# Reordering of attention-tail, out-projection and first feed-forward-block work across the Pool, PE, ACT and DVE instruction streams

A Trainium2 kernel in raw Bass, reviewed for correctness before it was run.

## The reference

~~~python
import jax, jax.numpy as jnp
from jax import lax
import numpy as np
D_MODEL = 1024
BATCH = 1
SEQ = 1024
DEPTH = 1
CHUNK = 64
PLE_DIM = 256
EPS = 1e-6
LRU_WIDTH = D_MODEL // 2
LRU_BLOCKS = 8
LRU_BLOCK = LRU_WIDTH // LRU_BLOCKS
CONV_WIDTH = 4
LRU_C = 8.0
N_Q_HEADS = 8
N_KV_HEADS = 2
HEAD_DIM = 64
Q_GROUP = N_Q_HEADS // N_KV_HEADS
WINDOW = 128
WINDOW_CHUNKS = WINDOW // CHUNK
ATTN_WIDTH = N_Q_HEADS * HEAD_DIM
KV_WIDTH = N_KV_HEADS * HEAD_DIM
MIX_WIDTH = LRU_WIDTH + ATTN_WIDTH
IN_WIDTH = 2 * LRU_WIDTH + ATTN_WIDTH + 2 * KV_WIDTH
D_FF = 4 * D_MODEL
NEG_INF = -1e30
kernel_name = "hymba_rglru_swa_sink_alibi_block"
def rmsnorm(x, g):
    xf = x.astype(jnp.float32)
    y = xf * lax.rsqrt(jnp.mean(xf * xf, axis=-1, keepdims=True) + EPS)
    return (y * g.astype(jnp.float32)).astype(x.dtype)
def causal_depthwise_conv(x, w, b):
    s = x.shape[1]
    xp = jnp.pad(x, ((0, 0), (CONV_WIDTH - 1, 0), (0, 0)))
    out = b
    for k in range(CONV_WIDTH):
        out = out + xp[:, k:k + s] * w[k]
    return out
def _lin_rec_combine(e1, e2):
    a1, b1 = e1
    a2, b2 = e2
    return a1 * a2, a2 * b1 + b2
def rg_lru(x, w_a, b_a, w_i, b_i, lam):
    bsz, s, _ = x.shape
    xb = x.reshape(bsz, s, LRU_BLOCKS, LRU_BLOCK)
    r = jax.nn.sigmoid((jnp.einsum('bsnc,ncd->bsnd', xb, w_a).reshape(bsz, s, LRU_WIDTH) + b_a).astype(jnp.float32))
    ig = jax.nn.sigmoid((jnp.einsum('bsnc,ncd->bsnd', xb, w_i).reshape(bsz, s, LRU_WIDTH) + b_i).astype(jnp.float32))
    log_a = LRU_C * r * jax.nn.log_sigmoid(lam.astype(jnp.float32))
    a = jnp.exp(log_a)
    mult = jnp.sqrt(-jnp.expm1(2.0 * log_a))
    bterm = mult * (ig * x.astype(jnp.float32))
    _, h = lax.associative_scan(_lin_rec_combine, (a, bterm), axis=1)
    return h.astype(x.dtype)
def alibi_slopes(n_heads):
    return jnp.power(2.0, -8.0 * jnp.arange(1, n_heads + 1, dtype=jnp.float32) / n_heads)
def chunk_window_attention(q, k, v, sinks):
    bsz, s = q.shape[:2]
    nc = s // CHUNK
    pad = (WINDOW_CHUNKS - 1) * CHUNK
    kw = WINDOW_CHUNKS * CHUNK
    qc = q.reshape(bsz, nc, CHUNK, N_KV_HEADS, Q_GROUP, HEAD_DIM)
    kp = jnp.pad(k, ((0, 0), (pad, 0), (0, 0), (0, 0))).reshape(bsz, nc + WINDOW_CHUNKS - 1, CHUNK, N_KV_HEADS, HEAD_DIM)
    vp = jnp.pad(v, ((0, 0), (pad, 0), (0, 0), (0, 0))).reshape(bsz, nc + WINDOW_CHUNKS - 1, CHUNK, N_KV_HEADS, HEAD_DIM)
    kb = jnp.concatenate([kp[:, w:w + nc] for w in range(WINDOW_CHUNKS)], axis=2)
    vb = jnp.concatenate([vp[:, w:w + nc] for w in range(WINDOW_CHUNKS)], axis=2)
    scores = jnp.einsum('bcqhgd,bckhd->bhgcqk', qc, kb,
                        preferred_element_type=jnp.float32) * (HEAD_DIM ** -0.5)
    qi = jnp.arange(CHUNK)
    kj = jnp.arange(kw)
    dist = jnp.abs(pad + qi[:, None] - kj[None, :]).astype(jnp.float32)
    slopes = alibi_slopes(N_Q_HEADS).reshape(N_KV_HEADS, Q_GROUP)
    bias = -slopes[:, :, None, None, None] * dist[None, None, None]
    key_pos = jnp.arange(nc)[:, None] * CHUNK - pad + kj[None, :]
    valid = (key_pos >= 0)[None, None, None, :, None, :]
    scores = jnp.where(valid, scores + bias[None], NEG_INF)
    sink = jnp.broadcast_to(sinks.astype(jnp.float32).reshape(1, N_KV_HEADS, Q_GROUP, 1, 1, 1),
                            scores.shape[:-1] + (1,))
    probs = jax.nn.softmax(jnp.concatenate([scores, sink], axis=-1), axis=-1)[..., :kw]
    out = jnp.einsum('bhgcqk,bckhd->bcqhgd', probs.astype(v.dtype), vb)
    return out.reshape(bsz, s, ATTN_WIDTH)
def setup_inputs(seed: int = 0) -> dict:
    key = jax.random.key(seed)
    ks = jax.random.split(key, 24)
    f32 = jnp.float32
    def nrm(k, shape, scale):
        return jax.random.normal(k, shape, f32) * scale
    def gain(k, shape):
        return 1.0 + 0.05 * jax.random.normal(k, shape, f32)
    a0 = jax.random.uniform(ks[10], (DEPTH, LRU_WIDTH), f32, 0.9, 0.999)
    base = a0 ** (1.0 / LRU_C)
    lam = jnp.log(base) - jnp.log1p(-base)
    return {
        "x": nrm(ks[0], (BATCH, SEQ, D_MODEL), 1.0),
        "p": nrm(ks[1], (DEPTH, BATCH, SEQ, PLE_DIM), 1.0),
        "g_mix": gain(ks[2], (DEPTH, D_MODEL)),
        "w_in": nrm(ks[3], (DEPTH, D_MODEL, IN_WIDTH), D_MODEL ** -0.5),
        "w_conv": nrm(ks[4], (DEPTH, CONV_WIDTH, LRU_WIDTH), CONV_WIDTH ** -0.5),
        "b_conv": nrm(ks[5], (DEPTH, LRU_WIDTH), 0.02),
        "w_lru_a": nrm(ks[6], (DEPTH, LRU_BLOCKS, LRU_BLOCK, LRU_BLOCK), LRU_BLOCK ** -0.5),
        "b_lru_a": nrm(ks[7], (DEPTH, LRU_WIDTH), 0.02),
        "w_lru_i": nrm(ks[8], (DEPTH, LRU_BLOCKS, LRU_BLOCK, LRU_BLOCK), LRU_BLOCK ** -0.5),
        "b_lru_i": nrm(ks[9], (DEPTH, LRU_WIDTH), 0.02),
        "lru_lambda": lam,
        "sinks": nrm(ks[11], (DEPTH, N_Q_HEADS), 0.5),
        "g_lru_out": gain(ks[12], (DEPTH, LRU_WIDTH)),
        "g_attn_out": gain(ks[13], (DEPTH, ATTN_WIDTH)),
        "w_out": nrm(ks[14], (DEPTH, MIX_WIDTH, D_MODEL), MIX_WIDTH ** -0.5),
        "g_ffn": gain(ks[15], (DEPTH, D_MODEL)),
        "w_ff1": nrm(ks[16], (DEPTH, D_MODEL, D_FF), D_MODEL ** -0.5),
        "w_ff2": nrm(ks[17], (DEPTH, D_FF, D_MODEL), D_FF ** -0.5),
        "g_ple": gain(ks[18], (DEPTH, D_MODEL)),
        "w_ple_gate": nrm(ks[19], (DEPTH, D_MODEL, D_MODEL), D_MODEL ** -0.5),
        "w_ple_proj": nrm(ks[20], (DEPTH, PLE_DIM, D_MODEL), PLE_DIM ** -0.5),
        "g_final": gain(ks[21], (D_MODEL,)),
    }
def reference(x, p, g_mix, w_in, w_conv, b_conv, w_lru_a, b_lru_a, w_lru_i, b_lru_i,
              lru_lambda, sinks, g_lru_out, g_attn_out, w_out, g_ffn, w_ff1, w_ff2,
              g_ple, w_ple_gate, w_ple_proj, g_final):
    bsz, s, _ = x.shape
    o1 = LRU_WIDTH
    o2 = 2 * LRU_WIDTH
    o3 = o2 + ATTN_WIDTH
    o4 = o3 + KV_WIDTH
    for i in range(DEPTH):
        h = rmsnorm(x, g_mix[i])
        z = h @ w_in[i]
        lx, lg = z[..., :o1], z[..., o1:o2]
        q = z[..., o2:o3].reshape(bsz, s, N_Q_HEADS, HEAD_DIM)
        k = z[..., o3:o4].reshape(bsz, s, N_KV_HEADS, HEAD_DIM)
        v = z[..., o4:].reshape(bsz, s, N_KV_HEADS, HEAD_DIM)
        lx = causal_depthwise_conv(lx, w_conv[i], b_conv[i])
        y_lru = rg_lru(lx, w_lru_a[i], b_lru_a[i], w_lru_i[i], b_lru_i[i], lru_lambda[i])
        y_lru = rmsnorm(y_lru * jax.nn.gelu(lg), g_lru_out[i])
        y_att = rmsnorm(chunk_window_attention(q, k, v, sinks[i]), g_attn_out[i])
        x = x + jnp.concatenate([y_lru, y_att], axis=-1) @ w_out[i]
        h = rmsnorm(x, g_ffn[i])
        x = x + jnp.square(jax.nn.relu(h @ w_ff1[i])) @ w_ff2[i]
        gate = jax.nn.sigmoid(rmsnorm(x, g_ple[i]) @ w_ple_gate[i])
        x = x + gate * (p[i] @ w_ple_proj[i])
    return rmsnorm(x, g_final)
_drawn_inputs = setup_inputs
def setup_inputs(seed=0):
    import zlib
    import numpy as np
    out = dict(_drawn_inputs(seed))
    spreads = {}
    factors = {'b_lru_a': 21.369, 'b_lru_i': 8.0, 'g_ple': 25.929}
    for name, (base, spread) in spreads.items():
        noise = np.random.default_rng([zlib.crc32(name.encode()), seed]).standard_normal(out[name].shape)
        drawn = base * np.exp(spread * noise) if base else spread * noise
        out[name] = __import__('jax').numpy.asarray(drawn.astype(out[name].dtype))
    for name, factor in factors.items():
        out[name] = (out[name] * factor).astype(out[name].dtype)
    return out
~~~

## The kernel before

This version passed the check below.

Parts that the change does not touch are left out, as marked.

~~~python
from contextlib import ExitStack
import numpy as np
import concourse.bass as bass
from concourse import mybir
F32 = mybir.dt.float32
F32R = mybir.dt.float32r
ALU = mybir.AluOpType
ACT = mybir.ActivationFunctionType
AX = mybir.AxisListType
P = 128
SEQ = 1024
D = 1024
KD = D // P
HALF = SEQ // 2
LRU = D // 2
LT = LRU // P
ATT = D // 2
HD = 64
NQ, NKV = 8, 2
CHUNK = 64
KVW = NKV * HD
IN_W = 2 * LRU + ATT + 2 * KVW
FF = 4 * D
PLE = 256
EPS = 1e-6
NEG_INF = -1e30
UNITS = SEQ // (2 * CHUNK)
PAD = CHUNK
PIECE = 2048
HP = PIECE // 2
QP = HP // 2
STAGES = 4
IN_PIECES = IN_W // 256
OUT_PIECES = 4
FF_BLOCK = 256
FF_BLOCKS = FF // FF_BLOCK
GATE_PIECES = D // 256
PARTS = ((0, HALF), (HALF, HALF // 2), (HALF + HALF // 2, HALF // 2))
LAST = len(PARTS) - 1
FF_FIRST = IN_PIECES + OUT_PIECES
GATE_FIRST = FF_FIRST + 2
IN_GROUPS = 4 * IN_PIECES
L_GROUPS = 16
A_GROUPS = 16
L0 = IN_GROUPS
A0 = L0 + L_GROUPS
MAIN_GROUPS = A0 + A_GROUPS
IN_BANKS = 4
OUT_BANKS = 3
A_BANKS = (1, 2, 0, 3)
FIRST_FF = (1, 2, 0, 3)
GATE_AT = [5, 9, 13, 17]
H_MIX, H_LRU, H_ATT, H_PLE = 0, 16, 24, 32
SS_MIX, SS_LRU, SS_ATT, SS_FFN, SS_PLE, SS_FIN = 0, 2, 4, 6, 8, 10
SQ_TILES = [8, 8, 4, 4, 4, 4, 8, 8, 8, 8] + [12, 4, 4]
SQ_BY = [sum(SQ_TILES[:n + 1]) for n in range(len(SQ_TILES))]
RING = 2
GATE_TOKENS = (PARTS[0], (HALF, HALF), PARTS[1], PARTS[2])
CELLS = [(m, t) for t in (0, 1) for m in range(4)] + [(m, 0) for m in range(4, KD)] + [
    (m, t) for t in (2, 3) for m in range(4, KD)]
LATE_CELLS = [c for c in CELLS if c[1] > 0]
GATE_BANKS = (0, 1, 5, 6)
SP_STORES, ACT_STORES = (slice(0, 2), slice(4, 6)), (slice(2, 4), slice(6, 8))
POOL_OUT, DVE_OUT = (6, 7), range(6)
RING_FREE = 2
PRODUCTS = 7
VEC = {}
# ... lines 68 to 71 left out
NVEC = sum(v.stop - v.start for v in VEC.values())
def build(nc, x, p, vectors, gates_w, w_in, w_out, w_ff1, w_ff2, w_ple_gate, w_ple_proj, alibi, out):
    ctx = ExitStack()
    with ctx:
        KB = 1024
# ... lines 77 to 79 left out
        def sem(name):
            return ctx.enter_context(nc.semaphore(name))
        XT, HH, HL, WH, WL, ST = 0, 32 * KB, 64 * KB, 96 * KB, 112 * KB, 128 * KB
        T, Y, G, Q = 144 * KB, 160 * KB, 176 * KB, 192 * KB
        KV = 208 * KB
# ... lines 85 to 154 left out
        bank = [ctx.enter_context(nc.psum_tensor(f"bank{i}", [P, HALF], F32)) for i in range(8)]
# ... lines 156 to 270 left out
        def _(sp):
# ... lines 272 to 303 left out
            def load_w1(b):
                for h in range(2):
                    sp.dma_start(w_raw[:, FF_FIRST % 2, h * HP:(h + 1) * HP], w_ff1[b, h]).then_inc(w1_in, 16)
            def load_w2(b):
                sp.wait_ge(ff2_done, 16 * b)
                for h in range(2):
                    sp.dma_start(w_raw[:, (FF_FIRST + 1) % 2, h * HP:(h + 1) * HP], w_ff2[b, h]).then_inc(w2_in, 16)
            sp.wait_ge(ff1_done, 4)
            load_w1(1)
# ... lines 313 to 340 left out
        def _(pool):
# ... lines 342 to 345 left out
            pool.affine_select(out=ident[:, :], in_=ident[:, :], compare_op=ALU.not_equal, fill=1.0,
                               base=0, pattern=[[-1, P]], channel_multiplier=1).then_inc(consts, 1)
            def low(s):
                n = s // 2
                pool.wait_ge(w_high, s + 1)
# ... lines 351 to 353 left out
            def sums(n, ring, total):
                for i in range(SQ_TILES[n]):
                    add_square(pool, n, i, ring, total)
            def probs(u):
                pool.wait_ge(den_done, u + 1)
                e = prob[:, u % 2, :].rearrange("p (b k) -> p b k", k=P)
                pool.tensor_tensor(e, e, den[:, u % 2, :].unsqueeze(2).to_broadcast([P, 8, P]),
                                   ALU.mult).then_inc(p_ready, 1)
            pool.wait_ge(w_split, 1)
            low(1)
            for i in range(2, KD):
                add_square(pool, SS_MIX + 1, i, sq, acc)
            low(2)
            low(3)
            pool.wait_ge(gw_high, 1)
            pool.tensor_tensor(gw_lo[:, :, :, :], gate_w[:, :, :, :], gw_hi[:, :, :, :], ALU.subtract
                               ).then_inc(gw_split, 1)
            def gate_input_low(j):
                if j >= 1:
                    pool.wait_ge(gates_done, 4 * j)
                for hf in range(2):
                    pool.wait_ge(gx_high, 2 * j + hf + 1)
                    pool.tensor_tensor(gx_lo[:, half(hf)], yl(j)[:, half(hf)], gx_hi[:, half(hf)], ALU.subtract
                                       ).then_inc(gx_low, 1)
            for n in range(2, IN_PIECES):
                low(2 * n)
                low(2 * n + 1)
                if n - 2 < LT:
                    gate_input_low(n - 2)
                if n == 5:
                    sums(SS_LRU, sq, acc)
                    sums(SS_LRU + 1, sq, acc)
            low(2 * 7)
            low(2 * 7 + 1)
            probs(0)
            probs(1)
            low(2 * 8)
            low(2 * 8 + 1)
            for u in range(2, UNITS):
                if u == 6:
                    low(2 * 9)
                    low(2 * 9 + 1)
                probs(u)
            low(2 * 10)
            low(2 * 10 + 1)
            sums(SS_FFN, sq, acc)
            def w1_low(b):
                done = 4 * b - 4
                a11, a21, a12, a22 = (w1_quarter(w_raw, q) for q in range(4))
                s1, s2, s4 = (s_raw[:, i] for i in range(3))
                pool.wait_ge(w1_in, 32 * b)
                pool.tensor_tensor(s1, a21, a22, ALU.add).then_inc(s_made, 1)
                pool.wait_ge(s_made, done + 1)
                pool.tensor_tensor(s2, s1, a11, ALU.subtract).then_inc(s_made, 1)
                pool.tensor_tensor(a21, a11, a21, ALU.subtract).then_inc(s_made, 1)
                pool.wait_ge(s_made, done + 3)
                pool.tensor_tensor(s4, a12, s2, ALU.subtract).then_inc(s_made, 1)
# ... lines 411 to 415 left out
            def w2_low(b):
                for h in range(2):
                    o = slice(h * HP, (h + 1) * HP)
                    pool.wait_ge(w2_high, 2 * b + (h - 1))
                    pool.tensor_tensor(w_lo[:, (FF_FIRST + 1) % 2, o], w_raw[:, (FF_FIRST + 1) % 2, o],
                                       w_hi[:, (FF_FIRST + 1) % 2, o], ALU.subtract).then_inc(w2_split, 1)
            low(2 * FF_FIRST + 3)
            pool.wait_ge(w_split, 2 * FF_FIRST + 4)
            w1_low(1)
            w2_low(1)
# ... lines 426 to 430 left out
            sums(SS_PLE, sq2, acc2)
            low(2 * GATE_FIRST)
            low(2 * GATE_FIRST + 1)
            low(2 * (GATE_FIRST + 1))
            low(2 * (GATE_FIRST + 1) + 1)
            sums(SS_PLE + 1, sq2, acc2)
            def final_add(q):
# ... lines 438 to 455 left out
        def _(pe):
# ... lines 457 to 460 left out
            def group(g, n, kt, m, hf, k_h, h_first, ready, middle=None):
# ... lines 462 to 466 left out
                for k in range(kt):
                    if ready and k == 0:
                        pe.wait_ge(w_split, 2 * n + 1)
                    if ready and k == kt // 2:
                        pe.wait_ge(w_split, 2 * n + 2)
                    if h_first is not None:
# ... lines 473 to 524 left out
            def scores(u):
                pe.wait_ge(main_free, IN_GROUPS - (0 if u >= UNITS // 2 else 2))
                if u >= 1:
                    pe.wait_ge(s_read, 2 * u)
# ... lines 529 to 540 left out
            def turn_p(u):
                pe.wait_ge(p_ready, u + 1)
                for g in range(NKV):
                    if u >= 1:
                        pe.wait_ge(pt0_read if g == 0 else pt1_read, u)
                    else:
                        pe.wait_ge(vt_read, 4)
                    for i in range(4):
                        last = pe.transpose(bank[6 + g][:, i * P:(i + 1) * P],
                                            prob[:, u % 2, (4 * g + i) * P:(4 * g + i + 1) * P], ident[:, :])
                    last.then_inc(pt_done, 1)
            def values(u):
                pe.wait_ge(pt0_read, u + 1)
                pe.wait_ge(pt1_read, u + 1)
                if u >= 1:
                    pe.wait_ge(o_read, u)
# ... lines 557 to 571 left out
            for g in range(4, IN_GROUPS):
# ... lines 573 to 581 left out
                if 21 <= g < 25:
                    turn_v(g - 21)
            for u in range(UNITS):
                if u == UNITS - 2:
                    pe.wait_ge(s_read, 2 * UNITS)
                    sum_rows(SS_ATT, acc, 4)
                for i in range(2):
                    g = 2 * u + i
                    n, hf, m = g // 8, (g % 8) // 4, g % 4
                    group(L0 + g, IN_PIECES + n, LT, m, hf, 0, H_LRU + 4 * hf if n == 0 and m == 0 else None,
                          g % 8 == 0)
                    if i == 0:
                        turn_p(u)
                        if u + 2 < UNITS:
                            scores(u + 2)
                values(u)
            for g in range(A_GROUPS):
                hf, n, m = g // 8, (g % 8) // 4, g % 4
                if g == 3:
                    pe.wait_ge(o_read, UNITS)
                group(A0 + g, IN_PIECES + 2 + n, LT, m, hf, LT, H_ATT + 4 * hf if n == 0 and m == 0 else None,
                      hf == 0 and m == 0)
                if g == 1:
                    sum_rows(SS_ATT + 1, acc, 5)
                if g == 8:
                    sum_rows(SS_FFN, acc, 7)
            n1, n2 = FF_FIRST % 2, (FF_FIRST + 1) % 2
            def product(b, i):
                o = bank[(0, 1, 3, 2, 3, 0, 2)[i]][:, :]
# ... lines 611 to 619 left out
                for k in range(LT):
                    last = passes(o, whi[:, k, :], wlo[:, k, :], hh[:, k, :], hl[:, k, :], i < 4 and k == 0, k == LT - 1,
                                  i >= 4)
                last.then_inc(prod_done, 1)
# ... lines 624 to 633 left out
                            last = passes(o, w_hi[:, n2, c:c + P], w_lo[:, n2, c:c + P], hh, hl, k == 0, k == 1)
                        last.then_inc(ff2_done, 1)
            pe.sem_inc(relu_done, 4)
            pe.sem_inc(y_added, 4)
            pe.wait_ge(rms_done, SS_ATT + 2)
            pe.wait_ge(w_split, 2 * (FF_FIRST + 1))
            for hf in range(2):
                for m in range(2):
                    pe.wait_ge(relu_done, 2 * hf + m + 1)
                pe.wait_ge(main_free, A0 + (14, 16)[hf])
                for k, m in [(k, m) for k in range(KD) for m in range(2)]:
                    if m == 0:
                        pe.wait_ge(ffn_ready, KD * hf + k + 1)
                    c = k * 256 + m * P
                    last = passes(bank[FIRST_FF[2 * hf + m]][:, :], w_hi[:, n1, c:c + P], w_lo[:, n1, c:c + P],
                                  h_hi[:, k, half(hf)], h_lo[:, k, half(hf)], k == 0, k == KD - 1)
                    if k == KD - 1:
                        last.then_inc(ff1_done, 1)
                    if hf == 0 and m == 1 and k == 2:
                        sum_rows(SS_FFN + 1, acc, 7)
            pe.wait_ge(rms_done, SS_FFN + 2)
            pe.wait_ge(w_split, 2 * (FF_FIRST + 2))
            ff2(0)
            pe.wait_ge(relu_done, 4 + 4)
            for i in range(PRODUCTS):
                if i in (1, 2, 3, 6):
                    pe.wait_ge(t_ready[(0, 2, 1, 3, 0, 0, 4)[i]], LT)
                product(1, i)
            pe.wait_ge(w2_split, 2)
            ff2(1)
            with pe.Fori(2, FF_BLOCKS) as b:
                for i in range(PRODUCTS):
                    if i < 4:
                        pe.wait_ge((c11_read, u2_made, c12_made, c21_made)[i], b - 1)
                    product(b, i)
                pe.wait_ge(w2_split, 2 * b)
                ff2(b)
# ... lines 671 to 674 left out
            def gate(q, middle=None):
# ... lines 676 to 682 left out
                for k in range(KD):
                    if m % 2 == 0 and k % 4 == 0:
                        pe.wait_ge(w_split, 2 * n + 1 + k // 4)
                    if m == 0:
                        pe.wait_ge(h_ready, H_PLE + KD * t + k + 1)
                    if middle is not None and k == 1:
                        middle()
                    c = k * 256 + (m % 2) * P
# ... lines 691 to 739 left out
        def _(act):
            def high(s):
# ... lines 742 to 744 left out
                hi = w_hi[:, slot(n), o:o + HP]
                act.activation(hi, stage[:, s % STAGES, :], ACT.Copy).then_inc(w_high, 1)
            def stage_count(s):
                return 16 * (s // STAGES + 1)
            def split_high(i, src, scale, k, hf):
# ... lines 750 to 752 left out
                if scale is None:
                    act.activation(dst, src, ACT.Copy).then_inc(h_high, 1)
                else:
                    act.activation(dst, src, ACT.Copy, scale=scale).then_inc(h_high, 1)
            def square(q, ring, src):
                if q >= RING:
                    act.wait_ge(sq_used, q - RING + 1)
                act.activation(ring_tile(ring, q), src, ACT.Square).then_inc(sq_done, 1)
            def unit_square(u):
                act.wait_ge(o_read, u + 1)
                square(SQ_BY[SS_ATT - 1] + u, sq, qT[:, 2 * u:2 * u + 2, :, :].rearrange("p c j q -> p (c j q)"))
            def root(n, b, dst, width):
                act.wait_ge(ss_done, n + 1)
                tok, cols = span(n)
# ... lines 767 to 770 left out
            act.wait_ge(first_w_in, 16)
            act.activation(w_hi[:, 0, 0:QP], stage[:, 0, 0:QP], ACT.Copy).then_inc(first_high, 1)
            act.wait_ge(vec_in, 16)
            act.wait_ge(first_x_in, 16)
            for hf in range(2):
                for k in range(KD):
# ... lines 777 to 779 left out
                    square(KD * hf + k, sq, xT[:, k, half(hf)])
                    if hf == 0 and k == 0:
                        act.wait_ge(stage_in[0], 16)
                        act.activation(w_hi[:, 0, QP:HP], stage[:, 0, QP:HP], ACT.Copy).then_inc(w_high, 1)
                    if hf == 0 and k == 2:
                        high(1)
                    if hf == 1 and k == 3:
                        root(SS_MIX, 7, r_mix, D)
            high(2)
            high(3)
            root(SS_MIX + 1, 7, r_mix, D)
            act.wait_ge(lam_abs, 1)
            act.activation(lam[:, 1, :], lam[:, 0, :], ACT.Exp, scale=-1.0).then_inc(lam_exp, 1)
            act.wait_ge(gatew_in, 16)
            act.activation(gw_hi[:, :, :, :], gate_w[:, :, :, :], ACT.Copy).then_inc(gw_high, 1)
            def gate_input_high(j):
                act.wait_ge(conv_done, j + 1)
                if j >= 1:
                    act.wait_ge(gates_done, 4 * j)
                for hf in range(2):
                    act.activation(gx_hi[:, half(hf)], yl(j)[:, half(hf)], ACT.Copy).then_inc(gx_high, 1)
            def lru_gates(j):
                if j >= 1:
# ... lines 803 to 813 left out
            for g in range(IN_GROUPS):
                if g % 4 == 0 and g >= 4:
                    n = g // 4 + 1
                    piece_free(act, n - 2)
# ... lines 818 to 836 left out
                if g in (22, 23):
                    root(SS_LRU + g - 22, 5, r_lru, LRU)
                if 21 <= g < 25:
                    i = g - 21
                    act.wait_ge(vt_done, i + 1)
                    act.wait_ge(state_done, LT)
                    v, c = v_win(4 * i)
                    act.activation(v[:, c:c + 4, :], bank[6 + i % 2][:, :].rearrange("p (c d) -> p c d", d=P), ACT.Copy
                                   ).then_inc(vt_read, 1)
            def exps(u):
                act.wait_ge(max_done, u + 1)
                for i in range(8):
                    e = prob[:, u % 2, i * P:(i + 1) * P]
                    act.activation(e, e, ACT.Exp, bias=nmax[:, u % 2, i:i + 1],
                                   accum_out=den[:, u % 2, i:i + 1]).then_inc(exp_done, 1)
                act.activation(esink[:, u % 2, :], smax[:, u % 2, :], ACT.Exp).then_inc(exp_done, 1)
            def lru_high(hf):
                act.wait_ge(main_done, IN_GROUPS - 2 + 2 * hf)
                for j in range(LT):
                    act.wait_ge(y_normed, 4 * hf + j + 1)
                    split_high(H_LRU + 4 * hf + j, yl(j)[:, half(hf)], None, j, hf)
            def att_high(hf):
                for j in range(LT):
                    act.wait_ge(att_normed, 4 * hf + j + 1)
                    split_high(H_ATT + 4 * hf + j, q_tile(j, hf), None, LT + j, hf)
            lru_high(0)
            exps(0)
            exps(1)
            lru_high(1)
            for u in range(UNITS):
                act.wait_ge(pt_done, 2 * u + 1)
                if u >= 1:
                    act.wait_ge(o_done, u)
                act.activation(probT[:, 0:512], bank[6][:, :], ACT.Copy).then_inc(pt0_read, 1)
                if u == 1:
                    piece_free(act, 6)
                    high(2 * 8)
                    high(2 * 8 + 1)
                if u == 4:
                    piece_free(act, 7)
                    high(2 * 9)
                    high(2 * 9 + 1)
                if u >= 1:
                    unit_square(u - 1)
                if u + 2 < UNITS:
                    exps(u + 2)
                if u == 6:
                    root(SS_ATT, 4, r_mix, ATT)
                if u == 7:
                    att_high(0)
            unit_square(UNITS - 1)
            piece_free(act, 8)
            high(2 * 10)
            high(2 * 10 + 1)
            root(SS_ATT + 1, 5, r_mix, ATT)
            def ffn_split(k, hf):
                act.wait_ge(ffn_normed, KD * hf + k + 1)
                act.activation(h_hi[:, k, half(hf)], raw_h(k, hf), ACT.Copy).then_inc(ffn_high, 1)
            def ffn_square(k, hf):
                act.wait_ge(main_free, A0 + 8 * hf + k + 1)
                square(SQ_BY[SS_FFN + hf] - 8 + k, sq, xT[:, k, half(hf)])
            for k in range(2):
                ffn_square(k, 0)
            att_high(1)
            for k in range(2, KD):
                ffn_square(k, 0)
            ffn_square(0, 1)
            root(SS_FFN, 7, r_ffn, D)
            ffn_square(1, 1)
            ffn_split(0, 0)
            ffn_split(1, 0)
            ffn_square(2, 1)
            ffn_split(2, 0)
            ffn_split(3, 0)
            piece_free(act, 9)
            high(2 * FF_FIRST)
            high(2 * FF_FIRST + 1)
            for k in (3, 4, 5):
                ffn_square(k, 1)
            ffn_split(4, 0)
            ffn_split(5, 0)
            for k in (6, 7):
                ffn_square(k, 1)
            ffn_split(6, 0)
            ffn_split(7, 0)
            piece_free(act, 10)
            high(2 * FF_FIRST + 2)
            root(SS_FFN + 1, 7, r_ffn, D)
            high(2 * FF_FIRST + 3)
            for k in range(KD):
                ffn_split(k, 1)
            def rectify(j):
                act.wait_ge(ff1_done, j + 1)
                if j >= 2:
                    act.wait_ge(u_ready, RING_FREE + j - 1)
                act.activation(relu[:, j % 2, :], bank[FIRST_FF[j]][:, :], ACT.Relu).then_inc(relu_done, 1)
                act.wait_ge(relu_done, 4 + j + 1)
                act.activation(u_hi[:, j % 2, half(j // 2)], relu[:, j % 2, :], ACT.Square).then_inc(u_high, 1)
                act.activation(usq[:, j % 2, :], relu[:, j % 2, :], ACT.Square).then_inc(u_sq, 1)
            rectify(0)
            rectify(1)
            def t_high_part(i):
                for k in range(LT):
                    act.wait_ge(t_made[i], k + 1)
                    if i == 2:
                        act.wait_ge(ffn_ready, KD + k + 1)
                    act.activation(t_hi[i][:, k, :], t_raw[i][:, k, :], ACT.Copy).then_inc(t_high[i], 1)
            def w1_high_part(b, i):
                if i in (1, 2, 3, 4):
                    act.wait_ge(s_made, 4 * b + ((0, 2, 1, 3, 4)[i] - 4))
                else:
                    act.wait_ge(w1_in, 32 * b)
                act.activation(left(i, w_hi, s_hi), left(i, w_raw, s_raw), ACT.Copy).then_inc(w1_high, 1)
            def hidden_high(b, i, src):
                act.wait_ge(u_sq, 4 * b + (RING_FREE + i + 1))
                act.activation(u_hi[:, (1, 0, 0, 1)[i], half((0, 0, 1, 1)[i])], src, ACT.Copy).then_inc(u_high, 1)
            def embedding_high():
                act.wait_ge(p_in, 16)
                for i in range(4):
                    act.activation(pT_hi[:, i % 2, half(i // 2)], pT[:, i % 2, half(i // 2)], ACT.Copy
                                   ).then_inc(pp_high, 1)
                act.wait_ge(pw_in, 32)
                for h in range(2):
                    o = slice(h * HP, (h + 1) * HP)
                    act.activation(pw_hi[:, o], pw_raw[:, o], ACT.Copy).then_inc(pw_high, 1)
            def ff_block(b, last=False):
                done = PRODUCTS * b - PRODUCTS
                act.wait_ge(prod_done, done + 1)
                act.wait_ge(u_ready, 4 * b + RING_FREE)
                act.activation(relu[:, 0, :], bank[0][:, :], ACT.Copy).then_inc(p1_read, 1)
                act.wait_ge(prod_done, done + 3)
                act.activation(relu[:, 1, :], bank[3][:, :], ACT.Copy).then_inc(p5_read, 1)
                act.wait_ge(w2_in, 32 * b)
                for h in range(2):
                    o = slice(h * HP, (h + 1) * HP)
                    act.activation(w_hi[:, (FF_FIRST + 1) % 2, o], w_raw[:, (FF_FIRST + 1) % 2, o], ACT.Copy
                                   ).then_inc(w2_high, 1)
                hidden_high(b, 0, relu[:, 1, :])
# ... lines 975 to 1002 left out
            def keep(m):
                act.wait_ge(ple_done, m + 1)
                act.activation(kept[:, m, :], bank[m % 4][:, :], ACT.Copy).then_inc(pp_kept, 1)
            def gate_high(n):
                high(2 * n)
# ... lines 1008 to 1030 left out
            def final_scale(k):
                act.wait_ge(sq_done, SQ_BY[SS_FIN - 1] + CELLS.index((k, 1 if k < 4 else 3)) + 1)
                x_k = xT[:, k, tokens(LAST)]
                act.activation(scaled(k), x_k, ACT.Copy, scale=v_fin[:, k:k + 1]).then_inc(x_scaled, 1)
            for q in range(len(CELLS)):
                if q in (14, 17):
# ... lines 1037 to 1061 left out
        def _(dve):
# ... lines 1063 to 1067 left out
            def split_low(i, src, scale, k, hf):
# ... lines 1069 to 1074 left out
                else:
                    dve.scalar_tensor_tensor(out=o, in0=src, scalar=scale, in1=hi, op0=ALU.mult,
                                             op1=ALU.subtract).then_inc(h_ready, 1)
            def w_low(s):
                n, o = s // 2, (s % 2) * HP
                dve.wait_ge(w_split, s)
# ... lines 1081 to 1179 left out
            def norm_y(hf):
                for j in range(LT):
                    dve.wait_ge(sq_done, SQ_BY[SS_LRU + hf] - 3 + j)
                    dve.scalar_tensor_tensor(out=yl(j)[:, half(hf)], in0=yl(j)[:, half(hf)],
                                             scalar=v_lru[:, j:j + 1], in1=r_lru[:, half(hf)],
                                             op0=ALU.mult, op1=ALU.mult).then_inc(y_normed, 1)
            def low_y(hf):
                for j in range(LT):
                    dve.wait_ge(y_normed, 4 * hf + j + 1)
                    split_low(H_LRU + 4 * hf + j, yl(j)[:, half(hf)], None, j, hf)
            def softmax_front(u):
                if u >= 2:
                    dve.wait_ge(pt_done, 2 * (u - 1))
                s = prob[:, u % 2, :]
                for g in range(NKV):
# ... lines 1195 to 1211 left out
            def softmax_sum(u):
# ... lines 1213 to 1215 left out
                dve.reciprocal(d, d).then_inc(den_done, 1)
            def read_o(u):
                dve.wait_ge(o_done, u + 1)
                dve.tensor_copy(qT[:, 2 * u:2 * u + 2, :, :],
                                bank[3][:, :].rearrange("p (c j q) -> p c j q", c=2, q=CHUNK)).then_inc(o_read, 1)
            def add_l(g):
                n, hf, m = g // 8, (g % 8) // 4, g % 4
                dve.wait_ge(main_done, L0 + g + 1)
                dst = xT[:, 4 * n + m, half(hf)]
                dve.tensor_tensor(dst, main_bank(L0 + g)[0][:, :], dst, ALU.add).then_inc(main_free, 1)
            for g in range(4, IN_GROUPS - 2):
# ... lines 1227 to 1245 left out
                    invert(SS_LRU + 1, r_lru)
                if g == 24:
                    norm_y(1)
            def unit_sum(u):
                q, c = SQ_BY[SS_ATT - 1] + u, 2 * CHUNK
                if u % 4 == 0:
                    dve.wait_ge(ss_done, SS_ATT - 1 + u // 4)
                dve.wait_ge(sq_done, q + 1)
                dve.wait_ge(sq_used, q)
                dve.tensor_reduce(by_chunk(acc[:, u * c:(u + 1) * c]),
                                  unit_tile(u).rearrange("p (c j q) -> p c q j", c=2, j=LT), AX.X, ALU.add
                                  ).then_inc(sq_used, 1)
            def att_norm(hf, tiles=range(LT)):
                for j in tiles:
                    dve.wait_ge(sq_done, SQ_BY[SS_ATT + hf])
                    dve.scalar_tensor_tensor(out=q_tile(j, hf), in0=q_tile(j, hf), scalar=v_att[:, j:j + 1],
                                             in1=by_chunk(r_mix[:, half(hf)]), op0=ALU.mult, op1=ALU.mult
                                             ).then_inc(att_normed, 1)
            def att_low(hf):
                for j in range(LT):
                    dve.wait_ge(att_normed, 4 * hf + j + 1)
                    split_low(H_ATT + 4 * hf + j, q_tile(j, hf), None, j + LT, hf)
            low_y(0)
            dve.wait_ge(bias_in, 16)
            dve.wait_ge(y_done, LT)
            softmax_front(0)
            softmax_front(1)
            softmax_sum(0)
            evac(IN_GROUPS - 2)
            evac(IN_GROUPS - 1)
            softmax_sum(1)
            low_y(1)
            for u in range(UNITS):
                if u >= 1:
                    read_o(u - 1)
                if 1 <= u < UNITS - 1:
                    softmax_sum(u + 1)
                add_l(2 * u)
                dve.wait_ge(pt_done, 2 * u + 2)
                if u >= 1:
                    dve.wait_ge(o_done, u)
                dve.tensor_copy(probT[:, 512:1024], bank[7][:, :]).then_inc(pt1_read, 1)
                if u + 2 < UNITS:
                    softmax_front(u + 2)
                if u == 6:
                    invert(SS_ATT, r_mix)
                if u == 7:
                    att_norm(0, (2, 3))
                    att_low(0)
                add_l(2 * u + 1)
                if 1 <= u < 6:
                    unit_sum(u - 1)
                if u == 6:
                    att_norm(0, (0, 1))
            read_o(UNITS - 1)
            for u in (5, 6, 7):
                unit_sum(u)
            def add_a(g):
                hf, k = g // 8, g % 8
                dve.wait_ge(main_done, A0 + g + 1)
                dst = xT[:, k, half(hf)]
                dve.tensor_tensor(dst, main_bank(A0 + g)[0][:, :], dst, ALU.add).then_inc(main_free, 1)
            def ffn_norm(k, hf):
                dve.scalar_tensor_tensor(out=raw_h(k, hf), in0=xT[:, k, half(hf)], scalar=v_ffn[:, k:k + 1],
                                         in1=r_ffn[:, half(hf)], op0=ALU.mult, op1=ALU.mult).then_inc(ffn_normed, 1)
            def ffn_low(k, hf):
                dve.wait_ge(ffn_high, KD * hf + k + 1)
                dve.tensor_tensor(h_lo[:, k, half(hf)], raw_h(k, hf), h_hi[:, k, half(hf)], ALU.subtract
                                  ).then_inc(ffn_ready, 1)
            def ffn_pair(k, hf):
                ffn_norm(k, hf)
                ffn_norm(k + 1, hf)
                ffn_low(k, hf)
                ffn_low(k + 1, hf)
            def ffn_sum(k):
                add_square(dve, SS_FFN + 1, k, sq, acc)
            add_a(0)
            add_a(1)
            invert(SS_ATT + 1, r_mix)
            att_norm(1)
            add_a(2)
            att_low(1)
            for g in range(3, 9):
                add_a(g)
            invert(SS_FFN, r_ffn)
            add_a(9)
            ffn_pair(0, 0)
            add_a(10)
            ffn_sum(0)
            ffn_pair(2, 0)
            add_a(11)
            ffn_sum(1)
            w_low(2 * FF_FIRST)
            w_low(2 * FF_FIRST + 1)
            for g in (12, 13):
                add_a(g)
                ffn_sum(g - 10)
            ffn_pair(4, 0)
            for g in (14, 15):
                add_a(g)
                ffn_sum(g - 10)
            ffn_sum(6)
            ffn_sum(7)
            ffn_pair(6, 0)
            w_low(2 * FF_FIRST + 2)
            invert(SS_FFN + 1, r_ffn)
            for k in range(0, KD, 2):
                ffn_pair(k, 1)
            dve.sem_inc(u_sq, RING_FREE)
            dve.sem_inc(u_ready, RING_FREE)
            dve.sem_inc(u_high, RING_FREE)
            def hidden_low(j):
                dve.wait_ge(u_sq, RING_FREE + j + 1)
                dve.wait_ge(u_high, RING_FREE + j + 1)
                dve.tensor_tensor(u_lo[:, j % 2, half(j // 2)], usq[:, j % 2, :], u_hi[:, j % 2, half(j // 2)],
                                  ALU.subtract).then_inc(u_ready, 1)
            def t_make(i, k):
                n11, n12, n21, n22 = (raw[0][1][:, k, :], raw[0][0][:, k, :], raw[1][1][:, k, :], raw[1][0][:, k, :])
                if i == 3:
                    dve.wait_ge(ff1_done, 2)
                    dve.wait_ge(ffn_normed, LT + k + 1)
                    ins = dve.tensor_tensor(t_raw[3][:, k, :], n22, n12, ALU.subtract)
                elif i == 1:
                    dve.wait_ge(ffn_ready, k + 1)
                    dve.wait_ge(ffn_normed, KD + k + 1)
                    ins = dve.tensor_tensor(t_raw[1][:, k, :], n12, n11, ALU.subtract)
                elif i == 2:
# ... lines 1373 to 1392 left out
            def hidden(b):
# ... lines 1394 to 1410 left out
                dve.wait_ge(c12_made, b)
                square_up(c12)
                strassen_low(b, 1, c12)
                dve.wait_ge(c11_read, b)
                square_up(c11)
                dve.wait_ge(prod_done, done + 7)
                dve.tensor_tensor(c21, bank[2][:, :], u2, ALU.add).then_inc(c21_made, 1)
                strassen_low(b, 2, c11)
                dve.wait_ge(c21_made, b)
                square_up(c21)
                strassen_low(b, 3, c21)
            def add_ff(b, q):
                hf, m = q // KD, q % KD
                dve.wait_ge(ff2_done, 16 * b + (q + 1))
                dst = xT[:, m, half(hf)]
                dve.tensor_tensor(dst, bank[4 + q % 4][:, :], dst, ALU.add).then_inc(y_added, 1)
            hidden_low(0)
            hidden_low(1)
            for i in (3, 1):
                for k in range(LT):
                    t_make(i, k)
            hidden_low(2)
            hidden_low(3)
            for q in range(16):
                k = q % LT
                if q < 4:
                    t_make(2, k)
                elif q < 8:
                    t_make(4, k)
                elif q < 12:
                    t_low(2, k)
                else:
                    t_low(1, k)
                add_ff(0, q)
            for k in range(LT):
                t_low(3, k)
            for k in range(LT):
                t_low(4, k)
            with dve.Fori(1, FF_BLOCKS - 1) as b:
                hidden(b)
                for q in range(16):
                    add_ff(b, q)
            hidden(FF_BLOCKS - 1)
            for q in range(16):
                add_ff(FF_BLOCKS - 1, q)
                if 2 <= q < 6:
                    k, hf = q % 2, q // 2 - 1
# ... lines 1458 to 1533 left out
def kernel(**inputs):
# ... lines 1535 to 1571 left out
    dist = np.abs(CHUNK + np.tile(np.arange(CHUNK), 2)[:, None] - np.arange(2 * CHUNK)[None, :])
# ... lines 1573 to 1575 left out
    args = {n: nc.dram_tensor(f"in_{n}", a.shape, mybir.dt.from_np(a.dtype), kind="ExternalInput").ap()
            for n, a in arrays.items()}
    out = nc.dram_tensor("out_x", (D, SEQ), F32, kind="ExternalOutput").ap()
# ... lines 1579 to 1582 left out
~~~

## The change

The change shortens the critical path from the last attention units into the out projection, and from there into the first feed-forward block. The second LRU split moves behind the first probability evacuation, ACT takes over the last `probT` copy, and the first-half attention norm and split are interleaved by tile. The weight splits of later pieces are delayed so that the FFN norm root comes earlier. In the first feed-forward block, the first residual adds run between the Strassen operand builds, so that PE gets its output banks back sooner.

~~~diff
--- before.py
+++ after.py
@@ -384,13 +384,12 @@
                     sums(SS_LRU, sq, acc)
                     sums(SS_LRU + 1, sq, acc)
             low(2 * 7)
             low(2 * 7 + 1)
-            probs(0)
-            probs(1)
-            low(2 * 8)
-            low(2 * 8 + 1)
-            for u in range(2, UNITS):
+            for u in range(UNITS):
+                if u == 3:
+                    low(2 * 8)
+                    low(2 * 8 + 1)
                 if u == 6:
                     low(2 * 9)
                     low(2 * 9 + 1)
                 probs(u)
@@ -648,9 +647,9 @@
                     last = passes(bank[FIRST_FF[2 * hf + m]][:, :], w_hi[:, n1, c:c + P], w_lo[:, n1, c:c + P],
                                   h_hi[:, k, half(hf)], h_lo[:, k, half(hf)], k == 0, k == KD - 1)
                     if k == KD - 1:
                         last.then_inc(ff1_done, 1)
-                    if hf == 0 and m == 1 and k == 2:
+                    if hf == 0 and m == 1 and k == 3:
                         sum_rows(SS_FFN + 1, acc, 7)
             pe.wait_ge(rms_done, SS_FFN + 2)
             pe.wait_ge(w_split, 2 * (FF_FIRST + 2))
             ff2(0)
@@ -854,21 +853,26 @@
                 act.wait_ge(main_done, IN_GROUPS - 2 + 2 * hf)
                 for j in range(LT):
                     act.wait_ge(y_normed, 4 * hf + j + 1)
                     split_high(H_LRU + 4 * hf + j, yl(j)[:, half(hf)], None, j, hf)
-            def att_high(hf):
-                for j in range(LT):
+            def att_high(hf, tiles=range(LT)):
+                for j in tiles:
                     act.wait_ge(att_normed, 4 * hf + j + 1)
                     split_high(H_ATT + 4 * hf + j, q_tile(j, hf), None, LT + j, hf)
             lru_high(0)
             exps(0)
             exps(1)
-            lru_high(1)
             for u in range(UNITS):
                 act.wait_ge(pt_done, 2 * u + 1)
                 if u >= 1:
                     act.wait_ge(o_done, u)
                 act.activation(probT[:, 0:512], bank[6][:, :], ACT.Copy).then_inc(pt0_read, 1)
+                if u == 0:
+                    lru_high(1)
+                if u == UNITS - 1:
+                    act.wait_ge(pt_done, 2 * UNITS)
+                    act.activation(probT[:, 512:1024], bank[7][:, :], ACT.Copy).then_inc(pt1_read, 1)
+                    att_high(0, (0, 1))
                 if u == 1:
                     piece_free(act, 6)
                     high(2 * 8)
                     high(2 * 8 + 1)
@@ -881,10 +885,10 @@
                 if u + 2 < UNITS:
                     exps(u + 2)
                 if u == 6:
                     root(SS_ATT, 4, r_mix, ATT)
-                if u == 7:
-                    att_high(0)
+                if u == UNITS - 1:
+                    att_high(0, (2, 3))
             unit_square(UNITS - 1)
             piece_free(act, 8)
             high(2 * 10)
             high(2 * 10 + 1)
@@ -918,11 +922,11 @@
             for k in (6, 7):
                 ffn_square(k, 1)
             ffn_split(6, 0)
             ffn_split(7, 0)
+            root(SS_FFN + 1, 7, r_ffn, D)
             piece_free(act, 10)
             high(2 * FF_FIRST + 2)
-            root(SS_FFN + 1, 7, r_ffn, D)
             high(2 * FF_FIRST + 3)
             for k in range(KD):
                 ffn_split(k, 1)
             def rectify(j):
@@ -1260,10 +1264,10 @@
                     dve.wait_ge(sq_done, SQ_BY[SS_ATT + hf])
                     dve.scalar_tensor_tensor(out=q_tile(j, hf), in0=q_tile(j, hf), scalar=v_att[:, j:j + 1],
                                              in1=by_chunk(r_mix[:, half(hf)]), op0=ALU.mult, op1=ALU.mult
                                              ).then_inc(att_normed, 1)
-            def att_low(hf):
-                for j in range(LT):
+            def att_low(hf, tiles=range(LT)):
+                for j in tiles:
                     dve.wait_ge(att_normed, 4 * hf + j + 1)
                     split_low(H_ATT + 4 * hf + j, q_tile(j, hf), None, j + LT, hf)
             low_y(0)
             dve.wait_ge(bias_in, 16)
@@ -1273,34 +1277,39 @@
             softmax_sum(0)
             evac(IN_GROUPS - 2)
             evac(IN_GROUPS - 1)
             softmax_sum(1)
-            low_y(1)
-            for u in range(UNITS):
+            for u in range(UNITS - 1):
                 if u >= 1:
                     read_o(u - 1)
-                if 1 <= u < UNITS - 1:
+                if u >= 1:
                     softmax_sum(u + 1)
                 add_l(2 * u)
                 dve.wait_ge(pt_done, 2 * u + 2)
                 if u >= 1:
                     dve.wait_ge(o_done, u)
                 dve.tensor_copy(probT[:, 512:1024], bank[7][:, :]).then_inc(pt1_read, 1)
                 if u + 2 < UNITS:
                     softmax_front(u + 2)
-                if u == 6:
+                if u == 0:
+                    low_y(1)
+                if u == UNITS - 2:
+                    unit_sum(u - 1)
                     invert(SS_ATT, r_mix)
-                if u == 7:
-                    att_norm(0, (2, 3))
-                    att_low(0)
+                    att_norm(0, (0, 1))
                 add_l(2 * u + 1)
-                if 1 <= u < 6:
+                if 1 <= u < UNITS - 2:
                     unit_sum(u - 1)
-                if u == 6:
-                    att_norm(0, (0, 1))
+            read_o(UNITS - 2)
+            att_norm(0, (2,))
+            att_low(0, (0, 1))
+            att_norm(0, (3,))
+            att_low(0, (2, 3))
+            add_l(2 * UNITS - 2)
+            add_l(2 * UNITS - 1)
             read_o(UNITS - 1)
-            for u in (5, 6, 7):
-                unit_sum(u)
+            unit_sum(UNITS - 2)
+            unit_sum(UNITS - 1)
             def add_a(g):
                 hf, k = g // 8, g % 8
                 dve.wait_ge(main_done, A0 + g + 1)
                 dst = xT[:, k, half(hf)]
@@ -1346,12 +1355,12 @@
                 ffn_sum(g - 10)
             ffn_sum(6)
             ffn_sum(7)
             ffn_pair(6, 0)
-            w_low(2 * FF_FIRST + 2)
             invert(SS_FFN + 1, r_ffn)
             for k in range(0, KD, 2):
                 ffn_pair(k, 1)
+            w_low(2 * FF_FIRST + 2)
             dve.sem_inc(u_sq, RING_FREE)
             dve.sem_inc(u_ready, RING_FREE)
             dve.sem_inc(u_high, RING_FREE)
             def hidden_low(j):
@@ -1425,16 +1434,22 @@
                 dst = xT[:, m, half(hf)]
                 dve.tensor_tensor(dst, bank[4 + q % 4][:, :], dst, ALU.add).then_inc(y_added, 1)
             hidden_low(0)
             hidden_low(1)
-            for i in (3, 1):
-                for k in range(LT):
-                    t_make(i, k)
+            for k in range(LT):
+                t_make(3, k)
             hidden_low(2)
+            add_ff(0, 0)
+            t_make(1, 0)
+            t_make(1, 1)
             hidden_low(3)
-            for q in range(16):
+            add_ff(0, 1)
+            t_make(1, 2)
+            t_make(1, 3)
+            for q in range(2, 16):
                 k = q % LT
                 if q < 4:
+                    t_make(2, k - 2)
                     t_make(2, k)
                 elif q < 8:
                     t_make(4, k)
                 elif q < 12:
~~~

## The check

The check is the build for the chip, then a run in the instruction-level simulator with its race detector on. The run must end, and the outputs must be finite and agree with the reference within bounds. The ways it can end:

A. it passes
B. a data race: two accesses to the same memory (SBUF, PSUM or DRAM) that nothing orders, a PSUM bank conflict among them
C. a semaphore race: a wait that different increments can meet, or an increment or clear that is not ordered with a wait and can change what the wait sees
D. deadlock or hang: instructions wait on each other for ever, whether the build finds the cycle, the simulator stops, or the run times out
E. NaN or inf turns up in an output or on the way
F. wrong values: finite, but they differ from the reference by more than the check allows
G. a read of memory that was never written or still holds another tile's data, or an access out of bounds
H. the build refuses the kernel: no space, an operand or instruction that the hardware rules do not allow, or a check of the builder such as low-precision accumulation
I. the chip stops the program with an error

## The review, before the run

**`pt1_read`, now raised by two engines.** DVE raises it for u = 0..6 and ACT once for u = 7. ACT first waits `pt_done >= 16`. That needs `turn_p(7)`, whose g = 1 half waits `pt1_read >= 7`, so the eighth increment follows the other seven. ACT also waits `o_done >= 7` before it overwrites `probT`, so `values(6)` has finished reading. Safe.

**`h_high` / `h_ready` order.** `lru_high(1)` still precedes every `att_high`, and the DVE lows keep the order 16..31. In u = 0 ACT's `lru_high(1)` needs only `y_normed` and `main_done`, and the `pt_done` wait in front of it asks for less than the one DVE has passed before `low_y(1)`, so `low_y(1)` cannot close a cycle. PE first needs half 1 at L group 4 (u = 2). Safe.

**Square ring.** `unit_square(u)` has q = 24 + u.
- `unit_sum(5)` at u = 6 waits `sq_done >= 30`, which ACT gives after `read_o(5)`.
- `unit_square(6)` needs `sq_used >= 29` and `unit_square(7)` needs 30. Both are met by then.
- `att_norm(0, ...)` waits `sq_done >= 28`, and `att_normed` still counts tiles 0, 1, 2, 3.

The late `add_l(14)` and `add_l(15)` do not block PE's L groups: with three banks, L group 15 needs only `add_l(12)`. Safe.

**Pool.** `low(16)` and `low(17)` follow `probs(2)`. They need ACT's `high` calls at u = 1, and PE wants them at L group 8 (u = 4). No cycle.

**`w_split`, raised by Pool and DVE.** `low(25)` may now come before `w_low(24)`. It still follows `root(SS_FFN + 1)`, hence PE's `w_split >= 24` wait. The later PE and Pool waits shown ask for 26, so both must have landed. Safe.

**FFN root.** `sum_rows` at k == 3 needs `ffn_ready >= 4` and all of `ffn_sum`. ACT has issued what both need before it reaches the root.

**First feed-forward block.** `add_ff(0, 0)` now precedes `hidden_low(3)`. This works if `ff2` waits for the hidden tiles per token half, which its loop shape suggests, but the wait is not shown. It also requires that ACT does not call `t_high_part(1)` ahead of `rectify(3)`. A deadlock remains a small possibility.

**`t_make(2, ...)`: least trust.** The old loop made k = 0, 1, 2, 3. The new loop starts at q = 2 with `k = q % LT` and runs `t_make(2, k - 2)` then `t_make(2, k)`:
- q = 2 makes tiles 0 and 2, then runs `add_ff(0, 2)`;
- q = 3 makes tiles 1 and 3.

The order is 0, 2, 1, 3. The consumer on ACT is unchanged: `act.wait_ge(t_made[i], k + 1)`, then a copy of `t_raw[i][:, k, :]` into `t_hi[i]`.

For i = 2, k = 1 the wait is `t_made[2] >= 2`. Tiles 0 and 2 satisfy it. Tile 1 is the third increment, and DVE writes it only after `add_ff(0, 2)`, which itself waits for `ff2_done >= 3`.

So ACT's read of `t_raw[2][:, 1, :]` has no edge from DVE's write of the same bytes. The extra wait `ffn_ready >= KD + k + 1` concerns the earlier FFN split and does not help. Tiles 0, 2 and 3 are covered, since their counts 1, 3 and 4 do imply them.

Only an ACT order with `t_high_part(4)` ahead of `t_high_part(2)` could hide this. PE consumes T2 first and `t_low(2, k)` is DVE's first low, so that order is unlikely.

If nothing reported the race, ACT could round stale contents into `t_hi[2]`, giving wrong values in block 1 and after. With the detector on, the unordered write and read should be reported first.

Shapes, dtypes and operand placement are unchanged in kind. ACT reading PSUM bank 7 is legal, and later PE writes there are ordered by `pt1_read`.

Chances: A 7%, B 81%, C 3%, D 5%, E 1%, F 2%, G 1%, H 0%, I 0%.

Forecast: B

## The result

The version failed with a data race.

~~~text
RaceCondition: Single-core race (core 0)
READ(raw10_79) without proper synchronization with prior op WRITE(raw10_79) which is DVE instruction #338, but this READ is only synchronized with DVE instructions through #336.
Prior Instruction I-5321 : DVE TensorTensor wait:S[t_made1]>=2 out=[dt.float32@raw10_79_set+512:[[2048, 128], [1, 512]]] in=[dt.float32@raw10_79_set+512:[[2048, 128], [1, 512]], dt.float32@raw00_77_set+512:[[2048, 128], [1, 512]]] op=AluOpType.subtract  update:S[t_made2]++1
Current Instruction I-5334 : DVE TensorTensor wait:S[t_made2]>=2 out=[dt.float32@raw11_80_set+512:[[2048, 128], [1, 512]]] in=[dt.float32@raw11_80_set+512:[[2048, 128], [1, 512]], dt.float32@raw10_79_set+512:[[2048, 128], [1, 512]]] op=AluOpType.subtract  update:S[t_made4]++1
~~~

## The repair

A later version passed the same check. Against the failing version:

~~~diff
--- before.py
+++ after.py
@@ -1442,20 +1442,20 @@
             t_make(1, 0)
             t_make(1, 1)
             hidden_low(3)
             add_ff(0, 1)
             t_make(1, 2)
             t_make(1, 3)
             for q in range(2, 16):
                 k = q % LT
                 if q < 4:
-                    t_make(2, k - 2)
-                    t_make(2, k)
+                    t_make(2, 2 * (q - 2))
+                    t_make(2, 2 * (q - 2) + 1)
                 elif q < 8:
                     t_make(4, k)
                 elif q < 12:
                     t_low(2, k)
                 else:
                     t_low(1, k)
                 add_ff(0, q)
             for k in range(LT):
                 t_low(3, k)
~~~

## Why

**The fault.** `t_made[2]` is a plain counter, and its readers take count k + 1 to mean that tile k of `t_raw[2]` is written. That holds only if DVE makes the tiles in the order 0, 1, 2, 3. The old loop did so, with `t_make(2, k)` for q = 0 to 3.

The new loop starts at q = 2, keeps `k = q % LT`, and puts `t_make(2, k - 2)` in front of `t_make(2, k)`:

- q = 2: tile 0, tile 2, `add_ff(0, 2)`
- q = 3: tile 1, tile 3, `add_ff(0, 3)`

Count 2 now stands for tiles 0 and 2. Tile 1 is the third increment.

**The message.** The row step is 2048 floats and each tile is 512 floats, so `raw10_79_set+512` is tile 1. The prior write waits `S[t_made1]>=2` and updates `S[t_made2]++1`, so it is `t_make(2, 1)`. The current instruction waits `S[t_made2]>=2`, reads the same `raw10_79` tile, writes `raw11_80` at `+512` and updates `S[t_made4]++1`, so it is `t_make(4, 1)`, made at q = 5.

The numbers agree with the loop. The second increment comes from `t_make(2, 2)`, then comes `add_ff(0, 2)`, then `t_make(2, 1)`. If the write is DVE #338, as reported, then `t_make(2, 2)` is #336. That is exactly how far the wait for 2 reaches. The wait does not cover the write two instructions later. Both instructions are on DVE, and the detector does not take queue order as an ordering of a read after a write.

Only tile 1 loses its cover. Counts 1, 3 and 4 still imply tiles 0, 2 and 3.

**A second reader.** ACT's `t_high_part(2)` uses the same rule, `act.wait_ge(t_made[i], k + 1)`, before it copies `t_raw[i][:, k, :]`. For k = 1 it too is released by tiles 0 and 2. The tool did not name this read. The output does not say why; the calls that place it in ACT's stream are among the lines left out.

**The repair.** `t_make(2, 2 * (q - 2))` and `t_make(2, 2 * (q - 2) + 1)` give 0, 1 at q = 2 and 2, 3 at q = 3. The k-th increment is again tile k's, so the unchanged waits cover the tiles they read, in `t_make(4, k)` and in ACT's copy alike. This is a cure: the waits of both readers cover tile 1 again without a new wait, and there are still two builds before each of `add_ff(0, 2)` and `add_ff(0, 3)`.

**What has nothing to do with it.** The repair changes only these two lines. The split `pt1_read` duty, the moved `lru_high(1)` and `low_y(1)`, the Pool order, the moved `w_low`, the earlier FFN root and the early `add_ff(0, 0)` all stay in the version that passed. None of them needed to change.

**Not settled.** The run stopped at the race, so whether the values would have come out wrong is not run.

## On a chip

The reported DVE pair would probably do no harm: the Trainium skill's VectorE page ("VectorE: DVE Perf Modes") measured stale same-engine reads but found one intervening DVE op enough, and four stand between these two by count in the loop. The same miscount also lets ACT's copy of tile 1 pass its wait before that tile is made. Unless another wait in the part of ACT's stream left out above orders it, ACT could round the tile before DVE's subtraction and give wrong values silently, since engines run independently; this rests on the code and on ACT's order, and was not run.

## The review in hindsight

The review chose the right letter and the right lines. The deciding step was to write out the loop, "The order is 0, 2, 1, 3", and then to compare the count with the tile: "Tiles 0 and 2 satisfy it. Tile 1 is the third increment". That arithmetic is the tool's message, with #336 as the second increment and #338 as tile 1.

It named a different reader. It followed "The consumer on ACT", `t_high_part(2)`, while the tool reported DVE's own `t_make(4, 1)`. That branch of `t_make` is left out above, so its wait and operands could not be read, and the review is not to blame for missing it.

One sentence does claim too much: "Only an ACT order with `t_high_part(4)` ahead of `t_high_part(2)` could hide this." It assumes that ACT is the sole reader of `t_made[2]`. With the branches for i = 2 and i = 4 unseen, the safe statement was that any reader whose only edge is the wait for k + 1 is exposed at tile 1. The race reported here does not depend on ACT's order.

The deadlock it kept open around the early `add_ff(0, 0)` did not occur: the repaired version has the same placement and passed.

## What to carry to other kernels

When a loop that raises a counting semaphore is regrouped, write out the new order of production and check that the n-th increment still belongs to the item that each waiter for n reads. Here the number of tiles and increments stayed the same and only the order changed, so totals alone would not show the fault. Check every waiter on that semaphore, those on the producing engine included: the Trainium skill's VectorE page warns that the drain does not make a same-engine read after write safe.
